# A change to a kernel

A Trainium2 kernel in Tile. Each change is traced through the code before it is run; then its result is given, and at the end why.

## The inputs

From the reference program:

~~~python
D_MODEL = 2048
BATCH = 1
SEQ = 512
DEPTH = 1
GRID_W = 64
ROPE_THETA = 10000.0
Q_BLOCK = 128
HEAD_DIM = 128
GQA_Q_HEADS = 8
GQA_KV_HEADS = 2
MLA_HEADS = 8
MLA_Q_RANK = 512
MLA_KV_RANK = 512
MLA_NOPE_DIM = 128
MLA_ROPE_DIM = 64
MLA_V_DIM = 128
N_BRANCHES = 2
D_FF = ((8 * D_MODEL + 3 * 256 - 1) // (3 * 256)) * 256
DEEPNORM_ALPHA = (2.0 * DEPTH) ** 0.25
DEEPNORM_BETA = (8.0 * DEPTH) ** -0.25
LN_EPS = 1e-5
RMS_EPS = 1e-6
GQA_Q_COLS = GQA_Q_HEADS * HEAD_DIM
GQA_KV_COLS = GQA_KV_HEADS * HEAD_DIM
GATE_COLS = N_BRANCHES * D_MODEL
IN_SIZES = [GQA_Q_COLS, GQA_KV_COLS, GQA_KV_COLS, MLA_Q_RANK, MLA_KV_RANK, MLA_ROPE_DIM, GATE_COLS]
IN_SPLITS = list(np.cumsum(IN_SIZES)[:-1].tolist())
IN_COLS = sum(IN_SIZES)
kernel_name = "hybrid_gqa_mla_gated_deepnorm_encoder"
_first_inputs = setup_inputs
_narrow_inputs = setup_inputs
~~~

The reference program's inputs, by name, type and shape:

~~~text
x: float32 [1, 512, 2048]
c: float32 [1, 2048]
w_ada: float32 [1, 2048, 12288]
b_ada: float32 [1, 12288]
w_in: float32 [1, 2048, 6720]
b_gates: float32 [1, 4096]
gqa_q_gain: float32 [1, 128]
gqa_k_gain: float32 [1, 128]
mla_q_gain: float32 [1, 512]
mla_kv_gain: float32 [1, 512]
w_mla_uq: float32 [1, 512, 1536]
w_mla_ukv: float32 [1, 512, 2048]
w_branch_gqa: float32 [1, 1024, 2048]
w_branch_mla: float32 [1, 1024, 2048]
w_out: float32 [1, 2048, 2048]
ln1_g: float32 [1, 2048]
ln1_b: float32 [1, 2048]
w_ffn_gate: float32 [1, 2048, 5632]
w_ffn_up: float32 [1, 2048, 5632]
w_ffn_down: float32 [1, 5632, 2048]
ln2_g: float32 [1, 2048]
ln2_b: float32 [1, 2048]
~~~

## The kernel

This version passes the check below. Parts that the changes do not touch are left out, as marked.

~~~python
import math
from contextlib import ExitStack
import numpy as np
import concourse.bass as bass
import concourse.tile as tile
from concourse import mybir
from concourse.masks import make_identity
from concourse._compat import with_exitstack
F32 = mybir.dt.float32
F32R = mybir.dt.float32r
AF = mybir.ActivationFunctionType
ALU = mybir.AluOpType
AX = mybir.AxisListType.X
PSUM = bass.MemoryType.PSUM
DRAM = bass.MemoryType.DRAM
P = 128
S = 512
D = 2048
KT = D // P
NT = S // P
FF = 5632
LAT = 512
LT = LAT // P
HD = 128
RD = 64
ALPHA = 2.0 ** 0.25
LN_EPS = 1e-5
RMS_EPS = 1e-6
GATE0 = 2624
N_EARLY = 12
BG_TOK, BG_GATES, BG_MLA, BG_MERGE = (1, 2.5, 5, 1.5)
N_SPLIT = 2
SH_STEP = 1
FILL = (2, 1, 1)
# ... lines 35 to 37 left out
XN_DVE = (1, 1, 1, 1)
H2_DVE = 0
@with_exitstack
def block_kernel(ctx: ExitStack, tc: tile.TileContext, x, c, w_ada, b_ada, w_in, b_gates, gqa_q_gain, gqa_k_gain,
# ... lines 42 to 49 left out
    def push(name, side, bufs=1, **kw):
        cm = tc.tile_pool(name=name, bufs=bufs, side=side, **kw)
        pool = cm.__enter__()
        stacks[side].append((name, cm))
        return pool
    def pop(name, side):
        top, cm = stacks[side].pop()
        assert top == name, (top, name)
        cm.__exit__(None, None, None)
    const = push("const", "left")
    stream = push("stream", "left")
    psum = ctx.enter_context(tc.tile_pool(name="psum", bufs=1, space=PSUM))
    dram = ctx.enter_context(tc.tile_pool(name="dram", bufs=1, space=DRAM))
    def bank(tag):
        return psum.tile([P, 512], F32, tag=tag, name="ps_" + tag, bufs={"g": 2, "s": 4, "t": 2}[tag])
    def mm3(ps, a, b, start, stop):
        (ah, al), (bh, bl) = a, b
        nc.tensor.matmul(ps, lhsT=ah, rhs=bh, start=start, stop=False)
        nc.tensor.matmul(ps, lhsT=ah, rhs=bl, start=False, stop=False)
        nc.tensor.matmul(ps, lhsT=al, rhs=bh, start=False, stop=stop)
    last = {}
    def raw_tile():
        return stream.tile([P, 1024], F32, tag="raw", name="raw", bufs=4)
    def load_raw(w, r0, nk, c0, n, src=raw_tile):
        raw = src()
        v = raw[:, :nk * n].rearrange("p (k n) -> p k n", k=nk)
        last["dma"] = nc.sync.dma_start(out=v, in_=w[r0:r0 + nk * P, c0:c0 + n].rearrange("(k p) n -> p k n", p=P))
        return raw, v
    def split(src, n):
        h = stream.tile([P, 1024], F32R, tag="wh", name="wh", bufs=4)
        l = stream.tile([P, 1024], F32R, tag="wl", name="wl", bufs=4)
        nc.scalar.copy(out=h[:, :n], in_=src)
        nc.vector.tensor_tensor(out=l[:, :n], in0=src, in1=h[:, :n], op=ALU.subtract)
        return h, l
    def load_split(w, r0, nk, c0, n):
        raw, _ = load_raw(w, r0, nk, c0, n)
        h, l = split(raw[:, :nk * n], nk * n)
        return (h[:, :nk * n].rearrange("p (k n) -> p k n", k=nk), l[:, :nk * n].rearrange("p (k n) -> p k n", k=nk))
    def pair(hl, *idx):
        return hl[0][idx], hl[1][idx]
    ident = const.tile([P, P], F32, name="ident")
    make_identity(nc, ident)
    ones = const.tile([P, P], F32, name="ones")
    nc.vector.memset(ones, 1.0)
    neghalf = const.tile([P, 4], F32, name="neghalf")
    nc.gpsimd.memset(neghalf, -0.5)
    bcols = const.tile([P, P], F32, name="bcols")
    vcols = const.tile([P, 2 * LT], F32, name="vcols")
    csil = const.tile([P, KT], F32, name="csil")
    modc = const.tile([P, 4 * KT], F32, name="modc")
    SHIFT1, SCALE1, SHIFT2, SCALE2 = 0, KT, 2 * KT, 3 * KT
    gbias = const.tile([P, 32], F32, name="gbias")
    qgain = const.tile([P, HD], F32, name="qgain")
    kgain = const.tile([P, HD], F32, name="kgain")
    tab_m = const.tile([P, NT, 2, RD], F32, name="tab_m")
    yg_d = dram.tile([8, P, S], F32, name="yg_d")
    gates_d = dram.tile([32, P, S], F32, name="gates_d")
    rows_d = dram.tile([2, D], F32, name="rows_d")
    h2_d = dram.tile([4, P, 4, S], F32, name="h2_d")
    x2_d = dram.tile([NT, P, D], F32, name="x2_d")
    hid_d = dram.tile([FF // (2 * P), P, 4, 256], F32, name="hid_d")
    set1_d = dram.tile([FF // (2 * P), P, 3, 256], F32, name="set1_d")
    set2_d = dram.tile([FF // (2 * P), P, 4, 256], F32, name="set2_d")
# ... lines 113 to 116 left out
    vrow = ph0.tile([KT, P], F32, name="vrow")
    nc.sync.dma_start(out=vrow, in_=c[0].rearrange("(j p) -> j p", p=P))
    xt = []
    for t in range(NT):
        a = xp0.tile([P, D], F32, name=f"xt{t}")
# ... lines 122 to 124 left out
    brow = ph0.tile([P, P], F32, name="brow")
    nc.scalar.dma_start(out=brow[0:96, :], in_=b_ada[0].rearrange("(j p) -> j p", p=P))
    nc.scalar.dma_start(out=brow[96:128, :], in_=b_gates[0].rearrange("(j p) -> j p", p=P))
    grow = ph0.tile([2 * LT, P], F32, name="grow")
# ... lines 129 to 140 left out
    def rstd_of(pool, var, eps, n=1, scale=None):
        r = pool.tile([P, 4], F32, tag="rstd", name="rstd", bufs=8)
        if scale is None:
            nc.gpsimd.tensor_scalar(out=r[:, :n], in0=var, scalar1=eps, scalar2=None, op0=ALU.add)
        else:
            nc.gpsimd.tensor_scalar(out=r[:, :n], in0=var, scalar1=scale, scalar2=eps, op0=ALU.mult, op1=ALU.add)
        nc.gpsimd.tensor_tensor(out=r[:, :n], in0=r[:, :n], in1=neghalf[:, :n], op=ALU.pow)
        return r
    def ln_stats(pool, st):
        mv = pool.tile([P, 2], F32, tag="mv", name="mv", bufs=8)
        nc.vector.bn_aggr(out=mv, in_=st)
        return mv, rstd_of(pool, mv[:, 1:2], LN_EPS)
    small = const
    xnT_all = ph0.tile([P, KT, S], F32, name="xnT")
    xnT = [xnT_all[:, k, :] for k in range(KT)]
    for t in range(NT):
        st = small.tile([P, 4, 6], F32, tag="bn", name="bn", bufs=8)
# ... lines 158 to 167 left out
    def bg_tile():
        return bgp["pool"].tile([P, 1024], F32, tag="braw", name="braw", bufs=3)
    def matvec(units, vec, n, done, src, ahead, pat="VA"):
        pool, nb = (bgp["pool"], 1) if ahead else (ph0, 2)
        acc = pool.tile([P, 512], F32, tag="acc", name="acc", bufs=nb)
        acc2 = pool.tile([P, 512], F32, tag="acc2", name="acc2", bufs=nb)
# ... lines 174 to 177 left out
        for w, r0, nk, c0 in units:
# ... lines 179 to 182 left out
            for k in range(nk):
# ... lines 184 to 193 left out
                else:
                    dst = acc2 if first[1] else pool.tile([P, 512], F32, tag="tmp", name="tmp", bufs=2)
# ... lines 196 to 210 left out
    def acc_columns(acc, n):
        ps = bank("t")
        for m in range(n // P):
            nc.tensor.matmul(ps[:, m:m + 1], lhsT=acc[:, m * P:(m + 1) * P], rhs=ones[:, 0:1], start=True, stop=True)
        return ps
    def ada_units(mod, kt0, n):
        nk = 1024 // n
        return [(w_ada, u * nk * P, nk, mod * D + kt0 * P) for u in range(KT // nk)]
    def ada_cols(mod, kt0, n, dst, plus1, src=None, ahead=0, pat="VA"):
        def done(acc):
            m = n // P
            ps = acc_columns(acc, n)
            o = modc[:, dst + kt0:dst + kt0 + m]
            b0 = 16 * mod + kt0
            nc.vector.tensor_tensor(out=o, in0=ps[:, 0:m], in1=bcols[:, b0:b0 + m], op=ALU.add)
            if plus1:
                nc.vector.tensor_scalar(out=o, in0=o, scalar1=1.0, scalar2=None, op0=ALU.add)
        return matvec(ada_units(mod, kt0, n), csil, n, done, src or bg_tile, ahead, pat)
    def ada_row(mod, j, dst):
        def done(acc):
            ps = bank("t")
            nc.tensor.matmul(ps, lhsT=ones, rhs=acc, start=True, stop=True)
            r = bgp["pool"].tile([P, 512], F32, tag="tmp", name="row", bufs=2)[0:1, :]
            nc.scalar.dma_start(out=r, in_=b_ada[0:1, mod * D + j * 512:mod * D + (j + 1) * 512])
            nc.vector.tensor_tensor(out=r, in0=ps[0:1, :], in1=r, op=ALU.add)
            nc.scalar.dma_start(out=rows_d[dst:dst + 1, j * 512:(j + 1) * 512], in_=r)
        return matvec(ada_units(mod, 4 * j, 512), csil, 512, done, bg_tile, 1)
    def gate_bias(p):
        def done(acc):
            ps = acc_columns(acc, 256)
            nc.vector.tensor_tensor(out=gbias[:, 2 * p:2 * p + 2], in0=ps[:, 0:2], in1=gbias[:, 2 * p:2 * p + 2], op=ALU.add)
        return matvec([(w_in, u * 512, 4, GATE0 + 256 * p) for u in range(4)], modc[:, SHIFT1:SHIFT1 + KT], 256, done, bg_tile, 1)
    def run_all(g):
        for _ in g:
            pass
    hT = [(ht_pool.tile([P, S], F32R, name=f"hTh{k}"), ht_pool.tile([P, S], F32R, name=f"hTl{k}")) for k in range(KT)]
    def scale_h(k):
        sc = modc[:, SCALE1 + k:SCALE1 + k + 1]
        h, l = hT[k]
        nc.scalar.mul(h, xnT[k], sc)
        nc.vector.scalar_tensor_tensor(out=l, in0=xnT[k], scalar=sc, in1=h.bitcast(F32), op0=ALU.mult, op1=ALU.subtract)
    def shift_h(k):
        sc = modc[:, SCALE1 + k:SCALE1 + k + 1]
        sh = modc[:, SHIFT1 + k:SHIFT1 + k + 1]
        h, l = hT[k]
        nc.vector.tensor_scalar(out=xnT[k], in0=xnT[k], scalar1=sc, scalar2=sh, op0=ALU.mult, op1=ALU.add)
        nc.scalar.copy(out=h, in_=xnT[k])
        nc.vector.tensor_tensor(out=l, in0=xnT[k], in1=h, op=ALU.subtract)
    def store_gate(ct, ps):
        g = gst.tile([P, S], F32, tag="gst", name="gst", bufs=3)
        nc.scalar.copy(out=g, in_=ps)
        nc.scalar.dma_start(out=gates_d[ct], in_=g)
    def gate_load(p, q):
        return load_split(w_in, q * 512, 4, GATE0 + 256 * p, 256)
    def gate_mm(hl, q, banks, ks=range(4)):
        for i in range(2):
            for k in ks:
                kt = 4 * q + k
                mm3(banks[i], pair(hl, slice(None), k, slice(i * P, (i + 1) * P)), hT[kt], kt == 0, kt == KT - 1)
    def gate_unit(p, q, banks):
        gate_mm(gate_load(p, q), q, banks)
    turn = [0]
    def any_tile():
        turn[0] += 1
        tag = ("raw", "wh", "wl")[turn[0] % 3]
        return stream.tile([P, 1024], F32, tag=tag, name="raw", bufs=4)
    def lead_tile():
        return lead.tile([P, 1024], F32, tag="lraw", name="lraw", bufs=8)
    def six():
        return [bank("s") for _ in range(4)] + [bank("g") for _ in range(2)]
    def steps(g, n):
        for _ in range(n):
            next(g, None)
    def scale_all(q):
        for k in range(4):
            scale_h(4 * q + k)
    def shift_all(q):
        for k in range(4):
            shift_h(4 * q + k)
# ... lines 290 to 345 left out
    def bg_all():
        for j in range(4):
            yield from ada_row(2, j, 0)
        for p in range(N_EARLY // 2):
            yield from gate_bias(p)
        for j in range(4):
            yield from ada_row(5, j, 1)
        for j in range(4):
            yield from ada_cols(4, 4 * j, 512, SCALE2, True, ahead=1)
        for j in range(4):
            yield from ada_cols(3, 4 * j, 512, SHIFT2, False, ahead=1)
    bg = bg_all()
    debt = [0.0]
    def bg_step(n):
        debt[0] += n
        while debt[0] >= 1.0:
            debt[0] -= 1.0
            next(bg, None)
    gq = push("gq", "right")
    p1 = push("p1", "right")
    tab_g = p1.tile([P, NT, 2, HD], F32, name="tab_g")
    nc.scalar.dma_start(out=tab_g, in_=rope_g)
    def tok_chunk(c0, n, banks):
        step = 2 if n <= 512 else 1
        for u in range(KT // step):
            hl = load_split(w_in, u * step * P, step, c0, n)
            for t in range(NT):
                for k in range(step):
                    kt = u * step + k
                    mm3(banks[t][:, :n], pair(hT[kt], slice(None), slice(t * P, (t + 1) * P)), pair(hl, slice(None), k),
                        kt == 0, kt == KT - 1)
            yield
    def rope(v, tab, nh, hd, tmp, eng=nc.gpsimd):
        n = nh * hd
        qv = v.rearrange("p (h i e) -> p h i e", h=nh, e=2)
        tv = tmp[:, :n].rearrange("p (h i e) -> p h i e", h=nh, e=2)
        sv = tab[:, 1, :].rearrange("p (i e) -> p i e", e=2)
        cv = tab[:, 0, :].unsqueeze(1).broadcast_to([P, nh, hd])
        q3 = v.rearrange("p (h d) -> p h d", h=nh)
        for e in range(2):
            eng.tensor_tensor(out=tv[:, :, :, e], in0=qv[:, :, :, 1 - e],
                                    in1=sv[:, :, e].unsqueeze(1).broadcast_to([P, nh, hd // 2]), op=ALU.mult)
        nc.vector.tensor_tensor(out=q3, in0=q3, in1=cv, op=ALU.mult)
        nc.vector.tensor_tensor(out=v, in0=v, in1=tmp[:, :n], op=ALU.add)
    def sumsq(pool, tag, src, nh, hd):
        ss = small.tile([P, 4], F32, tag="ss", name="ss", bufs=8)
        junk = pool.tile([P, 512], F32, tag=tag, name="junk", bufs=4)
        for h in range(nh):
            nc.scalar.activation(out=junk[:, :hd], in_=src[:, h * hd:(h + 1) * hd], func=AF.Square, accum_out=ss[:, h:h + 1])
        return ss
    def head_rstd(ev, nh):
        ss = sumsq(p1, "junk", ev, nh, HD)
        return rstd_of(small, ss[:, :nh], RMS_EPS, nh, 1.0 / HD)
    def head_norm_rope(ev, nh, gain, t, r):
        for h in range(nh):
            v = ev[:, h * HD:(h + 1) * HD]
            nc.vector.scalar_tensor_tensor(out=v, in0=v, scalar=r[:, h:h + 1], in1=gain, op0=ALU.mult, op1=ALU.mult)
        tmp = p1.tile([P, 512], F32, tag="tmp", name="rtmp", bufs=3)
        rope(ev[:, :nh * HD], tab_g[:, t], nh, HD, tmp)
    def transpose4(evs, c0, ps, rows=P):
        for t in range(NT):
            nc.tensor.transpose(ps[:rows, t * P:(t + 1) * P], evs[t][:, c0:c0 + rows], ident)
    kT = [(gq.tile([P, S], F32R, name=f"kTh{i}"), gq.tile([P, S], F32R, name=f"kTl{i}")) for i in range(2)]
    vG = [(gq.tile([P, 256], F32R, name=f"vGh{t}"), gq.tile([P, 256], F32R, name=f"vGl{t}")) for t in range(NT)]
    qT = [gq.tile([P, S], F32, name=f"qT{h}") for h in range(8)]
    def evac(pool, banks, n):
        evs = []
        for t in range(NT):
            ev = pool.tile([P, 576], F32, tag="ev", name="ev", bufs=4)
            nc.scalar.copy(out=ev[:, :n], in_=banks[t][:, :n])
            evs.append(ev)
        return evs
    def chunk_then(chunk, at, pending, rate):
        for i, _ in enumerate(chunk):
            bg_step(rate)
            if i == at and pending is not None:
                pending()
# ... lines 423 to 430 left out
        def tr():
            for i in range(2):
                ps = bank("t")
                transpose4(evs, i * HD, ps)
                h, l = kT[i]
                nc.scalar.copy(out=h, in_=ps)
                nc.vector.tensor_tensor(out=l, in0=ps, in1=h, op=ALU.subtract)
        return tr
    def post_q(banks, h0):
        evs = evac(p1, banks, 512)
        rs = [head_rstd(evs[t], 4) for t in range(NT)]
        for t in range(NT):
            head_norm_rope(evs[t], 4, qgain, t, rs[t])
        def tr():
            for i in range(4):
                ps = bank("t")
                transpose4(evs, i * HD, ps)
                nc.scalar.copy(out=qT[h0 + i], in_=ps)
        return tr
# ... lines 450 to 457 left out
    pend = post_q(banks, 4)
    def gate_units(pairs):
        for p in pairs:
            b = [bank("g"), bank("g")]
            for q in range(4):
                gate_unit(p, q, b)
                yield
            for i in range(2):
                store_gate(2 * p + i, b[i])
    fill = gate_units(range(N_EARLY // 2, 15))
    def fill_step(n):
        for _ in range(n):
            if next(fill, 1) is None:
                bg_step(BG_GATES)
# ... lines 472 to 474 left out
    def softmax(pool, sps, scale):
        ps_ = []
        for t in range(NT):
            mx = small.tile([P, 1], F32, tag="mx", name="mx", bufs=8)
            nc.vector.tensor_reduce(out=mx, in_=sps[t], axis=AX, op=ALU.max, negate=True)
            nb = small.tile([P, 1], F32, tag="nb", name="nb", bufs=8)
            nc.vector.tensor_scalar(out=nb, in0=mx, scalar1=scale, scalar2=None, op0=ALU.mult)
            p = pool.tile([P, S], F32, tag="p", name="p", bufs=4)
            sm = small.tile([P, 1], F32, tag="sm", name="sm", bufs=8)
            nc.scalar.activation(out=p, in_=sps[t], func=AF.Exp, bias=nb, scale=scale, accum_out=sm)
            rs = small.tile([P, 1], F32, tag="rs", name="rs", bufs=8)
# ... lines 486 to 489 left out
    def transpose_p(pool, pt, half):
        o = []
        for jp in range(2):
# ... lines 493 to 497 left out
            h = pool.tile([P, S], F32R, tag="pth", name="pth", bufs=4)
            l = pool.tile([P, S], F32R, tag="ptl", name="ptl", bufs=4)
# ... lines 500 to 503 left out
    def pv(ptT, vs):
        ps = bank("s")
        for half in range(2):
            for j in range(NT):
                mm3(ps[:, half * 256:(half + 1) * 256], vs[j], ptT[half][j], j == 0, j == NT - 1)
        return ps
    at1 = push("at1", "right")
    gscale = HD ** -0.5
    for h in range(8):
        qh = at1.tile([P, S], F32R, tag="qh", name="qh", bufs=2)
        ql = at1.tile([P, S], F32R, tag="ql", name="ql", bufs=2)
# ... lines 515 to 528 left out
        yt = gst.tile([P, S], F32, tag="gst", name="yt", bufs=3)
# ... lines 530 to 536 left out
    qlat = [(lat.tile([P, S], F32R, name=f"qlh{k}"), lat.tile([P, S], F32R, name=f"qll{k}")) for k in range(LT)]
    kvlat = [(lat.tile([P, S], F32R, name=f"kvh{k}"), lat.tile([P, S], F32R, name=f"kvl{k}")) for k in range(LT)]
    krh = lat.tile([P, S], F32R, name="krh")
    krl = lat.tile([P, S], F32R, name="krl")
    qs = [lat.tile([P, S], F32R, name=f"qs{h}") for h in range(8)]
    def lat_norm(evs):
        for t in range(NT):
            ss = sumsq(lw, "s4", evs[t], 1, LAT)
            r = rstd_of(small, ss[:, 0:1], RMS_EPS, 1, 1.0 / LAT)
            nc.vector.tensor_scalar(out=evs[t][:, :LAT], in0=evs[t][:, :LAT], scalar1=r[:, 0:1], scalar2=None, op0=ALU.mult)
    def lat_tr(evs, dst, g0):
        for k in range(LT):
            ps = bank("t")
            transpose4(evs, k * P, ps)
            gcol = vcols[:, g0 + k:g0 + k + 1]
            h, l = dst[k]
            nc.scalar.mul(h, ps, gcol)
            nc.vector.scalar_tensor_tensor(out=l, in0=ps, scalar=gcol, in1=h.bitcast(F32), op0=ALU.mult, op1=ALU.subtract)
# ... lines 555 to 560 left out
    evk = [lw.tile([P, 576], F32, tag="ev", name="ev", bufs=4) for _ in range(NT)]
# ... lines 562 to 569 left out
    for t in range(NT):
        tmp = lw.tile([P, 512], F32, tag="tmp", name="rtmp", bufs=2)
        rope(evk[t][:, 512:576], tab_m[:, t], 1, RD, tmp)
        kr = lw.tile([P, 512], F32, tag="s4", name="kr", bufs=4)
# ... lines 574 to 581 left out
    for u in range(2):
        raw = stream.tile([P, 1024], F32, tag="raw", name="raw", bufs=4)
# ... lines 584 to 595 left out
    for t in range(NT):
        tmp = lw.tile([P, 512], F32, tag="tmp", name="rtmp", bufs=2)
# ... lines 598 to 609 left out
    def slots(pool, c):
        big = [[pool.tile([P, 4, 512], F32R, tag=f"{c}{x}{g}", name=f"{c}{x}{g}") for x in "hl"] for g in range(2)]
        return big, [(big[i // 4][0][:, i % 4, :], big[i // 4][1][:, i % 4, :]) for i in range(8)]
# ... lines 613 to 615 left out
    def mtile(tag):
        return (mh.tile([P, S], F32R, tag=tag + "h", name=tag + "h", bufs=2),
                mh.tile([P, S], F32R, tag=tag + "l", name=tag + "l", bufs=2))
    def evac_hl(dst, ps):
        nc.scalar.copy(out=dst[0], in_=ps)
        nc.vector.tensor_tensor(out=dst[1], in0=ps, in1=dst[0], op=ALU.subtract)
    class Proj:
        pass
    def proj_qk(o, w):
        uq, uk = w
        ps = bank("g")
        for k in range(LT):
            mm3(ps, pair(uq, slice(None), k), qlat[k], k == 0, k == LT - 1)
        o.q = mtile("qn")
        evac_hl(o.q, ps)
        ps = bank("g")
        for k in range(LT):
            mm3(ps, pair(uk, slice(None), k), kvlat[k], k == 0, k == LT - 1)
        o.k = mtile("kn")
        evac_hl(o.k, ps)
    def qk_w(h):
        return load_split(w_mla_uq, 0, 4, h * 192, 128), load_split(w_mla_ukv, 0, 4, h * 256, 128)
    def v_w(i):
        raw = raw_tile()
        v = raw.rearrange("p (k h d) -> p k h d", k=4, h=2)
        for e in range(2):
            c0 = (2 * i + e) * 256 + P
            nc.sync.dma_start(out=v[:, :, e, :], in_=w_mla_ukv[:, c0:c0 + P].rearrange("(k p) d -> p k d", p=P))
        h, l = split(raw, 1024)
        return h.rearrange("p (k n) -> p k n", k=4), l.rearrange("p (k n) -> p k n", k=4)
    def proj_v(vs, w, t, ps):
        for k in range(LT):
            mm3(ps[:, (t % 2) * 256:(t % 2 + 1) * 256], pair(kvlat[k], slice(None), slice(t * P, (t + 1) * P)),
                pair(w, slice(None), k), k == 0, k == LT - 1)
        if t % 2 == 1:
            a = (mh.tile([P, S], F32R, tag="vmh", name="vmh", bufs=4), mh.tile([P, S], F32R, tag="vml", name="vml", bufs=4))
            evac_hl(a, ps)
            vs.append(a)
# ... lines 654 to 661 left out
    for half in range(2):
        hs = range(4 * half, 4 * half + 4)
        st4 = []
        for t in range(NT):
            s4 = lw.tile([P, 512], F32, tag="s4", name="s4", bufs=4)
# ... lines 667 to 718 left out
    for h in range(8):
        a = (yp.tile([P, S], F32R, name=f"yGh{h}"), yp.tile([P, S], F32R, name=f"yGl{h}"))
        yt = mw.tile([P, S], F32, tag="yt", name="yt", bufs=2)
# ... lines 722 to 725 left out
    for p in range(8):
# ... lines 727 to 737 left out
        for i in range(2):
            ct = 2 * p + i
            gt = []
            for br in range(2):
                g = mw.tile([P, S], F32, tag="gl", name="gl", bufs=4)
# ... lines 743 to 760 left out
    x2 = [xp.tile([P, D], F32, name=f"x2_{t}") for t in range(NT)]
    wo = push("wo", "right")
    gate1 = wo.tile([P, D], F32, name="gate1")
    g1 = wo.tile([P, D], F32, name="g1")
    b1 = wo.tile([P, D], F32, name="b1")
    big_a, h2 = slots(a_pool, "A")
    h2g = list(big_a)
    def neg_mean_rstd(mv, r):
        nb = small.tile([P, 1], F32, tag="nmr", name="nmr", bufs=8)
        nc.vector.tensor_scalar(out=nb, in0=mv[:, 0:1], scalar1=r[:, 0:1], scalar2=-1.0, op0=ALU.mult, op1=ALU.mult)
        return nb
    def affine(v, j, mv, r, nb, g, b, dve):
        if dve:
            nc.vector.scalar_tensor_tensor(out=v, in0=v, scalar=mv[:, 0:1], in1=g, op0=ALU.subtract, op1=ALU.mult)
            nc.vector.scalar_tensor_tensor(out=v, in0=v, scalar=r[:, 0:1], in1=b, op0=ALU.mult, op1=ALU.add)
        else:
            nc.scalar.activation(out=v, in_=v, func=AF.Identity, scale=r[:, 0:1], bias=nb)
            nc.vector.tensor_tensor(out=v, in0=v, in1=g, op=ALU.mult)
            nc.gpsimd.tensor_tensor(out=v, in0=v, in1=b, op=ALU.add)
    def ln1(t, st):
        mv, r = ln_stats(small, st)
        nb = neg_mean_rstd(mv, r)
        st2 = small.tile([P, 4, 6], F32, tag="bn", name="bn", bufs=8)
        for j in range(4):
            cs = slice(j * 512, (j + 1) * 512)
            v = x2[t][:, cs]
            affine(v, j, mv, r, nb, g1[:, cs], b1[:, cs], LN1_DVE[j])
            nc.vector.bn_stats(out=st2[:, j, :], in_=v)
        mv2, r2 = ln_stats(small, st2)
        nb2 = neg_mean_rstd(mv2, r2)
        xn = []
        for j in range(4):
            a = wo.tile([P, 512], F32, tag="xn", name="xn", bufs=4)
# ... lines 794 to 796 left out
            else:
                nc.scalar.activation(out=a, in_=v, func=AF.Identity, scale=r2[:, 0:1], bias=nb2)
            xn.append(a)
        return xn
    def h2_from(xn, t):
        if len(h2g) == 2:
            big_m, hm = slots(m0, "M")
            h2g.extend(big_m)
            h2.extend(hm)
        sl = slice(t * P, (t + 1) * P)
        for k4 in range(4):
# ... lines 808 to 810 left out
            tmp = wo.tile([P, 512], F32, tag="tmp", name="mt", bufs=2)
# ... lines 812 to 823 left out
    def out_half(half, hooks):
        sts = [small.tile([P, 4, 6], F32, tag="bn", name="bn", bufs=8) for _ in range(2)]
        for cc in range(4):
            cs = slice(cc * 512, (cc + 1) * 512)
            bb = [bank("s") for _ in range(2)]
            for u in range(8):
                hl = load_split(w_out, u * 256, 2, cc * 512, 512)
                if half == 0 and u in (2, 4, 6):
                    dst, src = {2: (gate1, rows_d[0]), 4: (g1, ln1_g[0]), 6: (b1, ln1_b[0])}[u]
                    with tc.issue_after(last["dma"].ins):
                        nc.sync.dma_start(out=dst[:, cs], in_=src[cs].partition_broadcast(P))
                if u in (3, 5):
                    t = 2 * half + (u - 3) // 2
                    with tc.issue_after(last["dma"].ins):
                        nc.sync.dma_start(out=x2[t][:, cs], in_=x2d[t * P:(t + 1) * P, cs])
                for i in range(2):
                    for k in range(2):
# ... lines 841 to 843 left out
                        mm3(bb[i], (mh_[:, sl], ml_[:, sl]), pair(hl, slice(None), k), kt == 0, kt == KT - 1)
                if (cc, u) in hooks:
                    hooks[cc, u]()
            for i in range(2):
                t = 2 * half + i
                tmp = wo.tile([P, 512], F32, tag="tmp", name="otmp", bufs=2)
                nc.vector.tensor_tensor(out=tmp, in0=bb[i], in1=gate1[:, cs], op=ALU.mult)
                nc.vector.scalar_tensor_tensor(out=x2[t][:, cs], in0=x2[t][:, cs], scalar=ALPHA, in1=tmp, op0=ALU.mult, op1=ALU.add)
                nc.vector.bn_stats(out=sts[i][:, cc, :], in_=x2[t][:, cs])
        return sts
    sts0 = out_half(0, {})
    xns = {}
    def start_ln(t, sts):
        xns[t] = ln1(t, sts[t % 2])
    start_ln(0, sts0)
    hooks = {(1, 3): lambda: (h2_from(xns[0], 0), start_ln(1, sts0)), (3, 3): lambda: h2_from(xns[1], 1)}
    sts1 = out_half(1, hooks)
    pop("m1", "left")
    sw = push("sw", "left")
    def etile():
        return sw.tile([P, 4, 256], F32, tag="eg", name="eg", bufs=2)
    SLOT = ((3, 1), (0, 2))
    def gu_units(f0, banks, cols, pcols=slice(None)):
        for w, bb in ((w_ffn_gate, banks[0:2]), (w_ffn_up, banks[2:4])):
            for q in range(4):
                hl = load_split(w, q * 512, 4, f0 * P, 256)
                for i in range(2):
                    for k in range(4):
                        kt = 4 * q + k
                        mm3(bb[i][:, pcols], pair(hl, slice(None), k, slice(i * P, (i + 1) * P)), pair(h2[kt], slice(None), cols),
                            kt == 0, kt == KT - 1)
    lead_hid = [etile() for _ in range(N_SPLIT)]
    def gu_half(g, half):
        cols = slice(half * 256, (half + 1) * 256)
        bb = [bank("s") for _ in range(2)]
        gu_units(2 * g, [bb[0][:, 0:256], bb[1][:, 0:256], bb[0][:, 256:512], bb[1][:, 256:512]], cols, slice(0, 256))
        for i in range(2):
            sg = lead_hid[g][:, SLOT[i][half], :]
            nc.scalar.activation(out=sg, in_=bb[i][:, 0:256], func=AF.Silu)
            nc.vector.tensor_tensor(out=sg, in0=sg, in1=bb[i][:, 256:512], op=ALU.mult)
    def store_hid(g, e):
        nc.scalar.dma_start(out=hid_d[g], in_=e)
    start_ln(2, sts1)
# ... lines 887 to 891 left out
    for t in range(NT):
        nc.scalar.dma_start(out=x2_d[t], in_=x2[t])
    pop("wo", "right")
    pop("xp", "right")
    sop = push("sop", "right")
    sh = sop.tile([P, KT // 2, 4, 256], F32R, name="sh")
    sl_ = sop.tile([P, KT // 2, 4, 256], F32R, name="sl")
    def token_sums(j):
        v = sw.tile([P, 2, 2, 256], F32, tag="tt", name="hv", bufs=2)
        nc.sync.dma_start(out=v.rearrange("p e h n -> p e (h n)"), in_=h2_d[j // 2][:, 2 * (j % 2):2 * (j % 2) + 2, :])
        ss = sw.tile([P, 4, 256], F32, tag="eu", name="ss", bufs=1)
        nc.gpsimd.tensor_tensor(out=ss[:, 0], in0=v[:, 0, 1], in1=v[:, 1, 1], op=ALU.add)
        nc.gpsimd.tensor_tensor(out=ss[:, 2], in0=v[:, 0, 1], in1=v[:, 0, 0], op=ALU.subtract)
        nc.vector.tensor_tensor(out=ss[:, 1], in0=ss[:, 0], in1=v[:, 0, 0], op=ALU.subtract)
        nc.vector.tensor_tensor(out=ss[:, 3], in0=v[:, 1, 0], in1=ss[:, 1], op=ALU.subtract)
        nc.scalar.copy(out=sh[:, j], in_=ss)
        nc.vector.tensor_tensor(out=sl_[:, j], in0=ss, in1=sh[:, j], op=ALU.subtract)
    for j in range(KT // 2):
        token_sums(j)
    for g in range(N_SPLIT):
        gu_half(g, 1)
        store_hid(g, lead_hid[g])
    def weight_sums(w, f0, u):
        raw, _ = load_raw(w, u * 512, 4, f0 * P, 256)
        b = raw.rearrange("p (j b n) -> p j b n", j=2, b=4)
        hr = sw.tile([P, 2, 3, P], F32R, tag="hr", name="hr", bufs=2)
        lr = sw.tile([P, 2, 3, P], F32R, tag="lr", name="lr", bufs=2)
        nc.scalar.copy(out=hr, in_=b[:, :, 1:4, :])
        nc.vector.tensor_tensor(out=lr, in0=b[:, :, 1:4, :], in1=hr, op=ALU.subtract)
        t = sw.tile([P, 2, 4, P], F32, tag="tt", name="tt", bufs=2)
        nc.gpsimd.tensor_tensor(out=t[:, :, 0:2, :], in0=b[:, :, 0:1, :].broadcast_to([P, 2, 2, P]), in1=b[:, :, 1:3, :], op=ALU.subtract)
        nc.gpsimd.tensor_tensor(out=t[:, :, 2, :], in0=b[:, :, 2, :], in1=t[:, :, 0, :], op=ALU.subtract)
        nc.gpsimd.tensor_tensor(out=t[:, :, 3, :], in0=b[:, :, 3, :], in1=t[:, :, 2, :], op=ALU.subtract)
        h, l = split(t.rearrange("p j b n -> p (j b n)"), 1024)
        return hr, lr, h.rearrange("p (j b n) -> p j b n", j=2, b=4), l.rearrange("p (j b n) -> p j b n", j=2, b=4)
    PRODUCTS = ((3, 0, True, 0, (0, 0), None), (0, 0, True, 2, (1, 0), None), (2, 1, True, 1, None, 3), (1, 1, True, -1, None, 0),
                (1, 0, False, -2, None, 2), (0, 1, False, -3, None, 1), (2, 0, False, -4, (1, 1), None))
    def strassen(w, f0, tags, hook=None):
        bk = [bank(tag) for tag in tags]
        for u in range(4):
            hr, lr, ht, lt = weight_sums(w, f0, u)
            if hook is not None and u > 0:
                hook(u - 1)
            for c, half, first, b0, tok, si in PRODUCTS:
                for i in range(2):
# ... lines 937 to 941 left out
                    else:
                        ap = (sh[:, j, si, :], sl_[:, j, si, :])
                    mm3(bk[c][:, half * 256:(half + 1) * 256], wp, ap, j == 0 and first, j == KT // 2 - 1 and (c == 3 or not first))
        return [x.rearrange("p (h n) -> p h n", h=2) for x in bk]
    def combine(e, bk):
        nc.scalar.copy(out=e[:, 2], in_=bk[3][:, 0])
        nc.vector.tensor_tensor(out=e[:, 0:2], in0=bk[0], in1=e[:, 2:3].broadcast_to([P, 2, 256]), op=ALU.add)
        nc.vector.tensor_tensor(out=e[:, 2:4], in0=bk[1], in1=e[:, 1:2].broadcast_to([P, 2, 256]), op=ALU.add)
        nc.vector.tensor_tensor(out=e[:, 1], in0=bk[1][:, 1], in1=e[:, 2], op=ALU.add)
        nc.vector.tensor_tensor(out=e[:, 2:4], in0=bk[2], in1=e[:, 2:4], op=ALU.add)
    N_PAIR = FF // (2 * P)
    GROUPS = [[2, 3, 4, 5, 6, 7, 8, 9, 10, 11, 12, 13]]
    PLAIN = [[0, 1, 14, 15], [16, 17, 18, 19]]
    N_LAST = 2
    by_sums = [g for grp in GROUPS for g in grp]
    RING = [(a_pool, "Ah0"), (a_pool, "Al0"), (a_pool, "Ah1"), (a_pool, "Al1"),
            (m0, "Mh0"), (m0, "Ml0"), (m0, "Mh1"), (m0, "Ml1")]
    place = [0, 0]
    def ring_tile(dt=F32R):
        pool, tag = RING[place[0] % len(RING)]
        place[0] += 1
        return pool.tile([P, 4, 512], dt, tag=tag, name=tag)
    extra_tiles = []
    def half_tile():
        place[1] += 1
        if extra_tiles and place[1] % 2:
            return extra_tiles[0].tile([P, 1024], F32, tag="tp", name="tp", bufs=4)
        return raw_tile()
    def load_set(arr, g, n):
        v = half_tile()[:, :n * 256].rearrange("p (b n) -> p b n", b=n)
        nc.sync.dma_start(out=v, in_=arr[g])
        tl = ring_tile()
        nc.scalar.copy(out=tl[:, 0:n, 0:256], in_=v)
        nc.vector.tensor_tensor(out=tl[:, 0:n, 256:512], in0=v, in1=tl[:, 0:n, 0:256], op=ALU.subtract)
        return tl
    def block(tl, b, i):
        return tl[:, b, i * P:(i + 1) * P], tl[:, b, 256 + i * P:256 + (i + 1) * P]
    set1, set2, plain_hid = {}, {}, {}
    def need1(g):
        set1[g] = load_set(set1_d, g, 3)
    def need2(g):
        set2[g] = load_set(set2_d, g, 4)
    def hidden_sums(g, eg, e):
        nc.gpsimd.tensor_tensor(out=e[:, 0], in0=eg[:, 1], in1=eg[:, 2], op=ALU.add)
        nc.gpsimd.tensor_tensor(out=e[:, 1], in0=e[:, 0], in1=eg[:, 3], op=ALU.subtract)
        nc.gpsimd.tensor_tensor(out=e[:, 2], in0=eg[:, 1], in1=eg[:, 3], op=ALU.subtract)
        nc.gpsimd.tensor_tensor(out=e[:, 3], in0=eg[:, 0], in1=e[:, 1], op=ALU.subtract)
        nc.scalar.dma_start(out=set1_d[g][:, 0:2, :], in_=e[:, 0:2])
        nc.scalar.dma_start(out=set1_d[g][:, 2, :], in_=eg[:, 3])
        for b, (t, k) in enumerate(((eg, 0), (e, 2), (eg, 2), (e, 3))):
            nc.scalar.dma_start(out=set2_d[g][:, b, :], in_=t[:, k])
    first = GROUPS[0]
    def early(u):
        need1(first[u])
    for g in range(N_SPLIT, N_PAIR):
# ... lines 997 to 1001 left out
        eu = sw.tile([P, 4, 256], F32, tag="eu", name="eu", bufs=1)
        combine(eu, bk)
        nc.vector.tensor_tensor(out=eg, in0=eg, in1=eu, op=ALU.mult)
        if g in by_sums:
            hidden_sums(g, eg, eu)
        else:
            store_hid(g, eg)
    pop("sw", "left")
    dr = push("dr", "left")
    RING += [(dr, f"D{i}") for i in range(4)]
    pop("sop", "right")
    xp = push("xp", "right")
    x2 = [xp.tile([P, D], F32, name=f"x3_{t}") for t in range(NT)]
    fw = push("fw", "right")
    gate2 = fw.tile([P, D], F32, name="gate2")
    extra_tiles.append(fw)
    turn8 = [0]
    def dbank():
        turn8[0] += 1
        return bank("ssssggtt"[(turn8[0] - 1) % 8])
    def quad(v, c):
        return v.rearrange("p (h q n) -> p h q n", h=2, q=2)[:, :, c, :]
    def w_rows(g, parity, c):
        r0 = g * 256 + parity * P
        return quad(w_ffn_down[r0:r0 + P, :], c)
    def weights1(g, c):
        a, b = half_tile(), half_tile()
        av, bv = a.rearrange("p (b n) -> p b n", b=2), b[:, :512]
        nc.sync.dma_start(out=av, in_=w_rows(g, 0, c))
        nc.sync.dma_start(out=bv, in_=w_rows(g, 1, c)[:, 1, :])
        nc.gpsimd.tensor_tensor(out=av[:, 1], in0=av[:, 1], in1=av[:, 0], op=ALU.subtract)
        nc.gpsimd.tensor_tensor(out=bv, in0=bv, in1=av[:, 1], op=ALU.subtract)
        ah, al = split(a, 1024)
        bh, bl = split(bv, 512)
        return ((2, (ah[:, :512], al[:, :512])), (1, (bh[:, :512], bl[:, :512])), (0, (ah[:, 512:], al[:, 512:])))
    def weights2(g, c):
        a, b = half_tile(), half_tile()
        av, bv = a.rearrange("p (b n) -> p b n", b=2), b.rearrange("p (b n) -> p b n", b=2)
        for j in range(2):
            nc.sync.dma_start(out=av[:, j], in_=w_rows(g, 1, c)[:, 1 - j, :])
            nc.sync.dma_start(out=bv[:, j], in_=w_rows(g, 0, c)[:, 1 - j, :])
        nc.gpsimd.tensor_tensor(out=bv, in0=bv, in1=av, op=ALU.subtract)
        nc.vector.tensor_tensor(out=bv[:, 1], in0=bv[:, 0], in1=bv[:, 1], op=ALU.subtract)
        ah, al = split(a, 1024)
        bh, bl = split(b, 1024)
        return ((3, (ah[:, :512], al[:, :512])), (0, (ah[:, 512:], al[:, 512:])), (1, (bh[:, :512], bl[:, :512])),
                (2, (bh[:, 512:], bl[:, 512:])))
    later = []
    LAG = 3
    def tick(fn):
        later.append(fn)
        if len(later) > LAG:
            f = later.pop(0)
            if f is not None:
                f()
    def products(pairs, sets, weights, c, step):
        bk = None
        for u, g in enumerate(pairs):
            ws = weights(g, c)
            if bk is None:
                bk = [dbank() for _ in range(2 * len(ws))]
            step(u, False)
            for j, (b, w) in enumerate(ws):
                for i in range(2):
                    mm3(bk[2 * j + i], block(sets[g], b, i), w, u == 0, u == len(pairs) - 1)
            step(u, True)
        return bk
    def tmp_tile():
        return fw.tile([P, 512], F32, tag="tmp", name="dtmp", bufs=3)
    def add(eng, v, ps):
        eng.tensor_tensor(out=v, in0=ps, in1=v, op=ALU.add)
    def convert(c, ts=range(NT)):
        for t in ts:
            zv = quad(x2[t], c)
            xc = half_tile().rearrange("p (b n) -> p b n", b=2)
            nc.scalar.dma_start(out=xc, in_=quad(x2_d[t], c))
            nc.gpsimd.tensor_tensor(out=zv, in0=zv, in1=quad(gate2, c), op=ALU.mult)
            nc.vector.scalar_tensor_tensor(out=zv, in0=xc, scalar=ALPHA, in1=zv, op0=ALU.mult, op1=ALU.add)
    def strassen_down(gi, following):
        pairs = GROUPS[gi]
        n = len(pairs)
        def z(half, ch, i, c):
            return x2[2 * half + i][:, ch * 1024 + c * 512:ch * 1024 + (c + 1) * 512]
        following = list(following)
        for c in range(2):
            def step(u, done):
                if gi == 0 and c == 0:
                    if not done and u + 3 < n:
                        need1(pairs[u + 3])
                    if done and u == 4:
                        for cc in range(4):
                            cs = slice(cc * 512, (cc + 1) * 512)
                            nc.scalar.dma_start(out=gate2[:, cs], in_=rows_d[1][cs].partition_broadcast(P))
                if done:
                    tick((lambda g=pairs[u]: need2(g)) if c == 1 else None)
            bk = products(pairs, set1, weights1, c, step)
            if gi == 0:
                for i in range(2):
                    nc.scalar.copy(out=z(0, 0, i, c), in_=bk[i])
                for i in range(2):
                    nc.vector.tensor_tensor(out=z(1, 0, i, c), in0=bk[2 + i], in1=z(0, 0, i, c), op=ALU.add)
                for i in range(2):
                    nc.vector.tensor_tensor(out=z(0, 1, i, c), in0=bk[4 + i], in1=z(1, 0, i, c), op=ALU.add)
                    nc.scalar.copy(out=z(1, 1, i, c), in_=z(0, 1, i, c))
            else:
                for i in range(2):
                    p1 = tmp_tile()
                    nc.scalar.copy(out=p1, in_=bk[i])
                    add(nc.gpsimd, z(0, 0, i, c), p1)
                    nc.vector.tensor_tensor(out=p1, in0=bk[2 + i], in1=p1, op=ALU.add)
                    add(nc.gpsimd, z(1, 0, i, c), p1)
                    nc.vector.tensor_tensor(out=p1, in0=bk[4 + i], in1=p1, op=ALU.add)
                    add(nc.gpsimd, z(0, 1, i, c), p1)
                    add(nc.gpsimd, z(1, 1, i, c), p1)
        final = gi == len(GROUPS) - 1
        for c in range(2):
            def step(u, done):
                if done:
                    tick(following.pop(0) if following and c == 1 else None)
                if done and c == 1 and final and u % 2 and u // 2 < NT:
                    convert(0, [u // 2])
            bk = products(pairs, set2, weights2, c, step)
            for i in range(2):
                add(nc.vector, z(0, 1, i, c), bk[i])
            for i in range(2):
                add(nc.vector, z(0, 0, i, c), bk[2 + i])
            for i in range(2):
                add(nc.vector, z(1, 0, i, c), bk[4 + i])
                add(nc.vector, z(1, 1, i, c), bk[4 + i])
            for i in range(2):
                add(nc.vector, z(1, 0, i, c), bk[6 + i])
        return following
    class Hid:
        def __init__(self, h, l):
            self.h, self.l = h, l
        def at(self, i, t):
            s = slice((t % 2) * P, (t % 2 + 1) * P)
            return self.h[:, SLOT[i][t // 2], s], self.l[:, SLOT[i][t // 2], s]
    def load_hid(g):
        e = half_tile().rearrange("p (c n) -> p c n", c=4)
        nc.sync.dma_start(out=e, in_=hid_d[g])
        tl = ring_tile()
        h, l = [tl[:, 2 * x:2 * x + 2, :].rearrange("p a (b n) -> p (a b) n", b=2) for x in range(2)]
        nc.scalar.copy(out=h, in_=e)
        nc.vector.tensor_tensor(out=l, in0=e, in1=h, op=ALU.subtract)
        plain_hid[g] = Hid(h, l)
    def down(pairs, cols, following):
        following = list(following)
        for n, cc in enumerate(cols):
            cs = slice(cc * 512, (cc + 1) * 512)
            bb = [dbank() for _ in range(NT)]
            for u, g in enumerate(pairs):
                hl = load_split(w_ffn_down, g * 256, 2, cc * 512, 512)
                for t in range(NT):
                    for k in range(2):
                        mm3(bb[t], plain_hid[g].at(k, t), pair(hl, slice(None), k), u == 0 and k == 0, u == len(pairs) - 1 and k == 1)
                tick(following.pop(0) if following and n == 3 else None)
            for t in range(NT):
                tmp = tmp_tile()
                nc.vector.tensor_tensor(out=tmp, in0=bb[t], in1=gate2[:, cs], op=ALU.mult)
# ... lines 1162 to 1165 left out
    def load_last(cc, u):
        def fn():
            raw, v = load_raw(w_ffn_down, (gl + u) * 256, 2, cc * 512, 512, half_tile)
            tl = ring_tile()
            nc.gpsimd.tensor_tensor(out=v, in0=v, in1=gate2[:, cc * 512:(cc + 1) * 512].unsqueeze(1).broadcast_to([P, 2, 512]), op=ALU.mult)
            nc.scalar.copy(out=tl[:, 0:2, :], in_=v)
            nc.vector.tensor_tensor(out=tl[:, 2:4, :], in0=v, in1=tl[:, 0:2, :], op=ALU.subtract)
            for k in range(2):
                wl[cc, 2 * u + k] = (tl[:, k, :], tl[:, 2 + k, :])
        return fn
    g2, b2 = [], []
    def load_affine(dst, src):
        def fn():
            tl = ring_tile(F32)
            for j in range(4):
                dst.append(tl[:, j, :])
                nc.scalar.dma_start(out=tl[:, j, :], in_=src[0, j * 512:(j + 1) * 512].partition_broadcast(P))
        return fn
    queue = [lambda g=g: load_hid(g) for grp in PLAIN + [[gl, gl + 1]] for g in grp]
    queue += [load_last(cc, u) for cc in range(4) for u in range(N_LAST)]
    queue += [load_affine(g2, ln2_g), load_affine(b2, ln2_b)]
    for gi in range(len(GROUPS)):
        if gi + 1 < len(GROUPS):
            left = strassen_down(gi, [lambda g=g: need1(g) for g in GROUPS[gi + 1]])
            assert not left
        else:
            spare = len(RING) - len(GROUPS[gi])
            for f in queue[:spare]:
                tick(f)
            queue = strassen_down(gi, queue[spare:])
    if PLAIN:
        convert(1)
        for grp in PLAIN:
            queue = down(grp, (0, 2, 1, 3), queue)
    while later:
        f = later.pop(0)
        if f is not None:
            f()
    for f in queue:
        f()
    if not PLAIN:
        convert(1)
    for t in range(NT):
        st = small.tile([P, 4, 6], F32, tag="bn", name="bn", bufs=8)
        for cc in range(4):
            ps = dbank()
            for k in range(4):
                mm3(ps, plain_hid[gl + k // 2].at(k % 2, t), wl[cc, k], k == 0, k == 3)
            v = x2[t][:, cc * 512:(cc + 1) * 512]
            nc.vector.tensor_tensor(out=v, in0=ps, in1=v, op=ALU.add)
            nc.vector.bn_stats(out=st[:, cc, :], in_=v)
        mv, r = ln_stats(small, st)
        nb = neg_mean_rstd(mv, r)
        for j in range(4):
            cs = slice(j * 512, (j + 1) * 512)
            v = x2[t][:, cs]
            affine(v, j, mv, r, nb, g2[j], b2[j], t == NT - 1 and j != 3)
            nc.sync.dma_start(out=out2d[t * P:(t + 1) * P, cs], in_=v)
    for side in ("left", "right"):
        while stacks[side]:
            pop(stacks[side][-1][0], side)
_INS = ["x", "c", "w_ada", "b_ada", "w_in", "b_gates", "gqa_q_gain", "gqa_k_gain", "mla_q_gain", "mla_kv_gain",
        "w_mla_uq", "w_mla_ukv", "w_branch_gqa", "w_branch_mla", "w_out", "ln1_g", "ln1_b",
        "w_ffn_gate", "w_ffn_up", "w_ffn_down", "ln2_g", "ln2_b"]
def _rope_tables(dim):
    quarter = dim // 4
    inv = np.float32(10000.0) ** (-np.arange(quarter, dtype=np.float32) / np.float32(quarter))
    tok = np.arange(S)
    ang = np.concatenate([(tok // 64).astype(np.float32)[:, None] * inv, (tok % 64).astype(np.float32)[:, None] * inv], axis=1)
    cos, sin = np.cos(ang).astype(np.float32), np.sin(ang).astype(np.float32)
    tab = np.stack([np.repeat(cos, 2, axis=1), np.stack([-sin, sin], axis=-1).reshape(S, dim)])
    return tab.reshape(2, NT, P, dim).transpose(2, 1, 0, 3)
def kernel(**inputs):
# ... lines 1239 to 1243 left out
    for name, a in given:
        a = np.ascontiguousarray(a)
        arrays[f"in_{name}_dram"] = a
        args.append(nc.dram_tensor(f"in_{name}_dram", a.shape, mybir.dt.from_np(a.dtype), kind="ExternalInput").ap())
    args.append(nc.dram_tensor("out_0_dram", (1, S, D), F32, kind="ExternalOutput").ap())
# ... lines 1249 to 1253 left out
~~~

## The check

Each version is built for the chip and then run in the instruction-level simulator with its race detector on. The run must end, and the outputs must be finite and agree with the reference within bounds. A version can fail by a data race, a semaphore race, a deadlock, NaN or inf, wrong values, a read of memory that it has not written, or a refusal by the build. The simulator fills memory that was never written with NaN and refuses most reads of bytes that still belong to an earlier tile. Tile gives a tile its slot at its first write; tiles of one tag take their slots in the order in which the code first writes them, while other ready work may be reordered; a deadlock over slots is found when the kernel is built.

## Change 1, to the kernel above

~~~diff
--- before.py
+++ after.py
@@ -910,7 +910,6 @@
         token_sums(j)
     for g in range(N_SPLIT):
         gu_half(g, 1)
-        store_hid(g, lead_hid[g])
     def weight_sums(w, f0, u):
         raw, _ = load_raw(w, u * 512, 4, f0 * P, 256)
         b = raw.rearrange("p (j b n) -> p j b n", j=2, b=4)
@@ -950,17 +949,22 @@
         nc.vector.tensor_tensor(out=e[:, 1], in0=bk[1][:, 1], in1=e[:, 2], op=ALU.add)
         nc.vector.tensor_tensor(out=e[:, 2:4], in0=bk[2], in1=e[:, 2:4], op=ALU.add)
     N_PAIR = FF // (2 * P)
-    GROUPS = [[2, 3, 4, 5, 6, 7, 8, 9, 10, 11, 12, 13]]
-    PLAIN = [[0, 1, 14, 15], [16, 17, 18, 19]]
+    GROUPS = [[2, 3, 4, 5, 6, 7, 8, 9, 10, 11, 12, 13], [0, 1, 14, 15, 16, 17, 18, 19]]
+    PLAIN = []
     N_LAST = 2
     by_sums = [g for grp in GROUPS for g in grp]
     RING = [(a_pool, "Ah0"), (a_pool, "Al0"), (a_pool, "Ah1"), (a_pool, "Al1"),
             (m0, "Mh0"), (m0, "Ml0"), (m0, "Mh1"), (m0, "Ml1")]
     place = [0, 0]
-    def ring_tile(dt=F32R):
-        pool, tag = RING[place[0] % len(RING)]
-        place[0] += 1
+    vacant = list(range(len(RING)))
+    held = {}
+    def ring_tile(who, dt=F32R):
+        n = vacant.pop(0)
+        held[who] = n
+        pool, tag = RING[n]
         return pool.tile([P, 4, 512], dt, tag=tag, name=tag)
+    def vacate(who):
+        vacant.append(held.pop(who))
     extra_tiles = []
     def half_tile():
         place[1] += 1
@@ -970,7 +974,7 @@
     def load_set(arr, g, n):
         v = half_tile()[:, :n * 256].rearrange("p (b n) -> p b n", b=n)
         nc.sync.dma_start(out=v, in_=arr[g])
-        tl = ring_tile()
+        tl = ring_tile((n, g))
         nc.scalar.copy(out=tl[:, 0:n, 0:256], in_=v)
         nc.vector.tensor_tensor(out=tl[:, 0:n, 256:512], in0=v, in1=tl[:, 0:n, 0:256], op=ALU.subtract)
         return tl
@@ -990,6 +994,8 @@
         nc.scalar.dma_start(out=set1_d[g][:, 2, :], in_=eg[:, 3])
         for b, (t, k) in enumerate(((eg, 0), (e, 2), (eg, 2), (e, 3))):
             nc.scalar.dma_start(out=set2_d[g][:, b, :], in_=t[:, k])
+    for g in range(N_SPLIT):
+        hidden_sums(g, lead_hid[g], sw.tile([P, 4, 256], F32, tag="eu", name="eu", bufs=1))
     first = GROUPS[0]
     def early(u):
         need1(first[u])
@@ -1008,6 +1014,7 @@
             store_hid(g, eg)
     pop("sw", "left")
     dr = push("dr", "left")
+    vacant += range(len(RING), len(RING) + 4)
     RING += [(dr, f"D{i}") for i in range(4)]
     pop("sop", "right")
     xp = push("xp", "right")
@@ -1074,7 +1081,7 @@
         for t in ts:
             zv = quad(x2[t], c)
             xc = half_tile().rearrange("p (b n) -> p b n", b=2)
-            nc.scalar.dma_start(out=xc, in_=quad(x2_d[t], c))
+            nc.sync.dma_start(out=xc, in_=quad(x2_d[t], c))
             nc.gpsimd.tensor_tensor(out=zv, in0=zv, in1=quad(gate2, c), op=ALU.mult)
             nc.vector.scalar_tensor_tensor(out=zv, in0=xc, scalar=ALPHA, in1=zv, op0=ALU.mult, op1=ALU.add)
     def strassen_down(gi, following):
@@ -1092,6 +1099,8 @@
                         for cc in range(4):
                             cs = slice(cc * 512, (cc + 1) * 512)
                             nc.scalar.dma_start(out=gate2[:, cs], in_=rows_d[1][cs].partition_broadcast(P))
+                if done and c == 1:
+                    vacate((3, pairs[u]))
                 if done:
                     tick((lambda g=pairs[u]: need2(g)) if c == 1 else None)
             bk = products(pairs, set1, weights1, c, step)
@@ -1116,6 +1125,8 @@
         final = gi == len(GROUPS) - 1
         for c in range(2):
             def step(u, done):
+                if done and c == 1:
+                    vacate((4, pairs[u]))
                 if done:
                     tick(following.pop(0) if following and c == 1 else None)
                 if done and c == 1 and final and u % 2 and u // 2 < NT:
@@ -1140,7 +1151,7 @@
     def load_hid(g):
         e = half_tile().rearrange("p (c n) -> p c n", c=4)
         nc.sync.dma_start(out=e, in_=hid_d[g])
-        tl = ring_tile()
+        tl = ring_tile((0, g))
         h, l = [tl[:, 2 * x:2 * x + 2, :].rearrange("p a (b n) -> p (a b) n", b=2) for x in range(2)]
         nc.scalar.copy(out=h, in_=e)
         nc.vector.tensor_tensor(out=l, in0=e, in1=h, op=ALU.subtract)
@@ -1155,6 +1166,8 @@
                 for t in range(NT):
                     for k in range(2):
                         mm3(bb[t], plain_hid[g].at(k, t), pair(hl, slice(None), k), u == 0 and k == 0, u == len(pairs) - 1 and k == 1)
+                if n == 3:
+                    vacate((0, g))
                 tick(following.pop(0) if following and n == 3 else None)
             for t in range(NT):
                 tmp = tmp_tile()
@@ -1166,7 +1179,7 @@
     def load_last(cc, u):
         def fn():
             raw, v = load_raw(w_ffn_down, (gl + u) * 256, 2, cc * 512, 512, half_tile)
-            tl = ring_tile()
+            tl = ring_tile(("w", cc, u))
             nc.gpsimd.tensor_tensor(out=v, in0=v, in1=gate2[:, cc * 512:(cc + 1) * 512].unsqueeze(1).broadcast_to([P, 2, 512]), op=ALU.mult)
             nc.scalar.copy(out=tl[:, 0:2, :], in_=v)
             nc.vector.tensor_tensor(out=tl[:, 2:4, :], in0=v, in1=tl[:, 0:2, :], op=ALU.subtract)
@@ -1176,10 +1189,10 @@
     g2, b2 = [], []
     def load_affine(dst, src):
         def fn():
-            tl = ring_tile(F32)
+            tl = ring_tile(("affine", id(dst)), F32)
             for j in range(4):
                 dst.append(tl[:, j, :])
-                nc.scalar.dma_start(out=tl[:, j, :], in_=src[0, j * 512:(j + 1) * 512].partition_broadcast(P))
+                nc.sync.dma_start(out=tl[:, j, :], in_=src[0, j * 512:(j + 1) * 512].partition_broadcast(P))
         return fn
     queue = [lambda g=g: load_hid(g) for grp in PLAIN + [[gl, gl + 1]] for g in grp]
     queue += [load_last(cc, u) for cc in range(4) for u in range(N_LAST)]
~~~

### Trace

1. Hunks, in order.
 - `store_hid(g, lead_hid[g])` goes, so `hid_d[0..1]` is no longer written.
 - `GROUPS` gains a second list of 8 pairs, `PLAIN` becomes `[]`, and `ring_tile` takes an owner and pops `vacant`. `vacate` returns a place.
 - `load_set` passes owner `(n, g)`.
 - `hidden_sums` runs on both `lead_hid` tiles, with a tile of tag "eu" in `sw`.
 - `vacant` gains four places beside the `D0..D3` tags.
 - The `x2_d` load of `convert` moves from the scalar queue to sync.
 - `strassen_down` vacates `(3, g)` and `(4, g)` at `c == 1`.
 - `load_hid`, `down`, `load_last` and `load_affine` pass owners; the `load_affine` DMA also moves to sync.

2. Removed store: does anything still read `hid_d[0]` to `hid_d[19]`? The only reader is `load_hid`, queued for `PLAIN + [[gl, gl + 1]]`, now just `gl` and `gl + 1`. The definition of `gl` is left out. N_PAIR = 5632/256 = 22; `by_sums` covers 0..19, so the loop sends 20 and 21 to `store_hid(g, eg)`. With N_LAST = 2 and 20 pairs grouped, `gl` fits 20. `down` is never called.

3. Are the lead tiles complete and laid out as `hidden_sums` expects? `gu_half(g, half)` writes `lead_hid[g][:, SLOT[i][half], :]` with `SLOT = ((3, 1), (0, 2))`. Half 1 fills blocks 1 and 2; half 0 fills 3 and 0. The half 0 call sits in left-out lines, but the removed store already sent the whole tile to DRAM. The old plain groups read both lead tiles (0, 1) and loop tiles (14 to 19) through the same `Hid.at`, so lead and loop tiles share one layout, and `hidden_sums` already consumed loop tiles.
 In `hidden_sums`, e[0], e[1], e[2], e[3] are all written by gpsimd before a DMA reads them, and all operands are SBUF tiles.

4. Tag "eu" has one buffer. First writes in order: eight `ss` tiles of `token_sums`, the two new tiles, then `eu` per loop trip. Each one's readers, the DMAs of `hidden_sums` included, are coded before the next first write. Tag "eg" has two buffers, both lead tiles; the trip for g = 2 needs `lead_hid[0]` released, and its last readers are DMAs issued before the loop. No cycle. All shapes are the old [P, 4, 256], so `sw` does not grow.

5. Can `vacant.pop(0)` meet an empty list, or return a place still needed? Start: `vacant` = 0..7. The hook wiring is left out; three early calls of `need1` fit `u + 3`, since the hook runs for u = 1, 2, 3. These take 0, 1, 2, the same tags as the old counter. `vacant += range(len(RING), len(RING) + 4)` runs before `RING +=`, so it adds 8..11, and the tags D0..D3 get exactly those indices.
 Group 0, set 1, c = 0: `need1(pairs[u + 3])` for u = 0..8 takes 3..11. Twelve are held and none is vacant. Twelve ticks of None leave `later` with three Nones.
 c = 1: each done step vacates one, then ticks `need2`. At u = 0, 1, 2 a None pops. At u = 3 four places are free and `need2(pairs[0])` takes place 0. At u = 11 nine are taken of twelve vacated; three `need2` calls wait.

6. Set 2, c = 0: u = 0, 1, 2 run those three calls, using the last free places, so `set2` for pairs 9..11 exists well before u = 9. At c = 1 `following` holds eight `need1` calls of group 1, appended at u = 0..7 and run at u = 3..10; at u = 3 four places are free. The end has four vacant, `later` = three Nones, and `following` empty, so `assert not left` holds.

7. Group 1: `spare` = 12 - 8 = 4. Four ticks remove three Nones and run `load_hid(20)`; three are vacant. Set 1, c = 0: u = 0, 1, 2 run the other hidden load and `load_last(0, 0)`, `load_last(0, 1)`; none vacant, eight sets and four others held. c = 1: u = 3..7 run five `need2`, leaving three free and three waiting. Set 2, c = 0: those three run at u = 0..2, ahead of their use at u = 5..7. c = 1: eight items enter `later`; u = 3..7 run five of them. Eight vacated less five leaves three, and the flush of `later` runs `load_last(3, 1)` and the two affine loads, taking exactly three. Finally 2 + 8 + 2 = 12 are held. No empty pop and no key missing from `held`.

8. Is a place handed on while matmuls still read it? `vacate` is called from `step(u, True)`, after every `mm3` of that pair, and only at `c == 1`, the last sweep over that set. The new tile is a new tile of the same one-buffer tag, so its first write waits for the old tile's readers. All these precede it in program order, which rules out a slot cycle as well. F32 and F32R tiles are both 8 KiB per partition.

9. The `else` branch in `strassen_down` runs for the first time. `p1 = tmp_tile()` is local there and hides the pool only inside that function. `nc.scalar.copy(out=p1, in_=bk[i])`, then gpsimd adds read only `p1` and `z`, both SBUF; the PSUM page bars GpSimd from PSUM and no such operand occurs. Each Vector add has one PSUM input, within that page's limit. Algebra: `p1` goes M, M + bk2, M + bk2 + bk4, added to z00, z10, then z01 and z11. Group 0 gives z00 = M, z10 = z00 + bk2, z01 = z10 + bk4, z11 = z01. Equal sums. The three "tmp" buffers serve two live tiles at most.

10. PSUM banks: group 0 draws 6 + 6 + 8 + 8 = 28, so group 1 starts at index 4 of "ssssggtt". Its draws are ggttss, ssggtt, ssssggtt, ssssggtt: never over 4 s, 2 g or 2 t at once. Each bank is a tile, and evacuations of older tiles come earlier in program order.

11. Is the residual applied exactly once, after the Strassen sums? `final` holds only for gi = 1. With n = 8, u = 1, 3, 5, 7 give t = 0, 1, 2, 3, so all four tokens get `convert(0, ...)`, after the c = 0 additions. `quad(x2[t], 0)` covers columns 0:512 and 1024:1536, the same ones `z` uses at c = 0; c = 1 touches the rest. `if not PLAIN: convert(1)` runs after the flush and before the last products. `load_last` multiplies weights by `gate2`, loaded during group 0 at u = 4.

12. The moved DMAs: `x2_d` is a DRAM tile written by scalar-queue DMAs much earlier; the sync read carries a tracked dependency, which must be a semaphore wait since the DMA page says that even the same queue or engine does not order a DMA that reads what an earlier DMA wrote. Tile generates it. The affine DMAs write a fresh ring tile, tracked alike. In-order issue on sync cannot block itself: everything each waits for is coded earlier.

13. Rounding: eight more pairs use the same three-term high/low products and sums that twelve pairs already used, so the error should stay of the same order.

14. Weighing: no fault was found. The riskiest new access is the reuse of ring places by `need2` and `load_last`; it is closed by `vacate((3, pairs[u]))` and `vacate((4, pairs[u]))` standing after the last `mm3`, with counts that reach zero but never underflow. Residual doubt lies in left-out lines (`gl`, the early hook, parts of `strassen`). The forecast is that the version passes.

Verdict before the run: it passes the check (chance of passing: 88 in 100).

### Result

The version passed the check. It also gave the right result on a Trainium2 chip.

## Why change 1 passed

A near version deadlocked:

~~~text
DeadlockException: Deadlock detected!
Tile D0_25602 (needed by I-25604, InstTensorCopy from kernel.py::1172) is waiting for a slot of tag 'D0' (without tag= or offset=, a tile's tag is its name) of pool 'dr' (bufs=1); all of that tag's slots are held by D0_24474.
Tile D1_25652 (needed by I-25654, InstTensorCopy from kernel.py::1172) is waiting for a slot of tag 'D1' (without tag= or offset=, a tile's tag is its name) of pool 'dr' (bufs=1); all of that tag's slots are held by D1_24517.
[cut]
~~~

From that version to this one (the hunks that bear on the fault; 3 others are left out):

~~~diff
--- before.py
+++ after.py
@@ -957,8 +957,13 @@
             (m0, "Mh0"), (m0, "Ml0"), (m0, "Mh1"), (m0, "Ml1")]
     place = [0, 0]
-    def ring_tile(dt=F32R):
-        pool, tag = RING[place[0] % len(RING)]
-        place[0] += 1
+    vacant = list(range(len(RING)))
+    held = {}
+    def ring_tile(who, dt=F32R):
+        n = vacant.pop(0)
+        held[who] = n
+        pool, tag = RING[n]
         return pool.tile([P, 4, 512], dt, tag=tag, name=tag)
+    def vacate(who):
+        vacant.append(held.pop(who))
     extra_tiles = []
     def half_tile():
@@ -1010,4 +1015,5 @@
     pop("sw", "left")
     dr = push("dr", "left")
+    vacant += range(len(RING), len(RING) + 4)
     RING += [(dr, f"D{i}") for i in range(4)]
     pop("sop", "right")
@@ -1094,4 +1100,6 @@
                             cs = slice(cc * 512, (cc + 1) * 512)
                             nc.scalar.dma_start(out=gate2[:, cs], in_=rows_d[1][cs].partition_broadcast(P))
+                if done and c == 1:
+                    vacate((3, pairs[u]))
                 if done:
                     tick((lambda g=pairs[u]: need2(g)) if c == 1 else None)
@@ -1118,4 +1126,6 @@
         for c in range(2):
             def step(u, done):
+                if done and c == 1:
+                    vacate((4, pairs[u]))
                 if done:
                     tick(following.pop(0) if following and c == 1 else None)
@@ -1142,5 +1152,5 @@
         e = half_tile().rearrange("p (c n) -> p c n", c=4)
         nc.sync.dma_start(out=e, in_=hid_d[g])
-        tl = ring_tile()
+        tl = ring_tile((0, g))
         h, l = [tl[:, 2 * x:2 * x + 2, :].rearrange("p a (b n) -> p (a b) n", b=2) for x in range(2)]
         nc.scalar.copy(out=h, in_=e)
@@ -1168,5 +1180,5 @@
         def fn():
             raw, v = load_raw(w_ffn_down, (gl + u) * 256, 2, cc * 512, 512, half_tile)
-            tl = ring_tile()
+            tl = ring_tile(("w", cc, u))
             nc.gpsimd.tensor_tensor(out=v, in0=v, in1=gate2[:, cc * 512:(cc + 1) * 512].unsqueeze(1).broadcast_to([P, 2, 512]), op=ALU.mult)
             nc.scalar.copy(out=tl[:, 0:2, :], in_=v)
~~~

The easiest place to break was the choice of ring place for the last eight queue items. The near version counted blindly: `RING[place[0] % len(RING)]`. Its grouped loads take 12 places for set 1, 12 for set 2 and 8 for the second group's set 1, so the four `spare` items take `D0` to `D3`; `load_hid(20)` and `load_hid(21)` fall on `D0` and `D1`. The second group's eight `need2` calls take the first eight tags, and the next item, `load_last(1, 0)`, meets `D0` again. The hidden tile there is read by the final `mm3` products, which also need `load_last`'s weights, so the slot cannot come free.

The message fits: the waiting `InstTensorCopy` at kernel.py::1172 is the `nc.scalar.copy` in `load_last`, held up by `D0_24474` and `D1_24517`, likely the two hidden tiles.

`vacant.pop(0)` offers only places not yet taken, or given up by `vacate((3, pairs[u]))` and `vacate((4, pairs[u]))`; the two hidden tiles are never vacated. The rule, one buffer per tag held until its last reader, comes from the message and the code. The earlier passing kernel kept the blind counter safely: its queue held twenty items, eight plain hidden tiles whose readers in `down` need none of the later items, and then twelve long-lived tiles that made exactly one lap.

The trace in hindsight. Steps 5 to 8 decided it: recounted, the places run from four vacant after the first group to zero at the end, with twelve held (2 hidden, 8 weight and 2 affine tiles), and no pop meets an empty list. The trace did not count the blind lap that the new grouping would have made, so it closed the risk without naming the deadlock avoided.

Step 2 rested on the left-out definition of `gl`, step 5 on the left-out hook wiring, and step 13 on an estimate of the rounding. The result settles these, and the run on a chip gave right values as well.

To carry over. When regrouping work changes how many tiles pass through a ring of one-buffer tags, count which place each long-lived tile gets and whether a later tile lands on it before its last reader, especially where that reader also needs the later tile.
